# A change to a kernel

A Trainium2 kernel in raw Bass. Each change is traced through the code before it is run; then its result is given, and at the end why.

## The inputs

From the reference program:

~~~python
D_MODEL = 1024
BATCH = 1
SEQ = 256
DEPTH = 2
CHUNK = 64
BLOCK = 128
N_META = 16
PAD_FRONT = BLOCK - N_META
HEAD_DIM = 64
SB_WIDTH = D_MODEL // 2
SB_HEADS = SB_WIDTH // HEAD_DIM
RWKV_WIDTH = D_MODEL // 2
RWKV_HEADS = RWKV_WIDTH // HEAD_DIM
DECAY_RANK = max(32, round(1.8 * D_MODEL ** 0.5 / 32) * 32)
AAA_RANK = max(32, round(1.8 * D_MODEL ** 0.5 / 32) * 32)
MV_RANK = max(32, round(1.3 * D_MODEL ** 0.5 / 32) * 32)
GATE_RANK = max(32, round(0.6 * D_MODEL ** 0.8 / 32) * 32)
RWKV_COLS = 3 * RWKV_WIDTH + DECAY_RANK + AAA_RANK + GATE_RANK
RWKV_SPLITS = (RWKV_WIDTH, RWKV_WIDTH + DECAY_RANK, 2 * RWKV_WIDTH + DECAY_RANK,
               3 * RWKV_WIDTH + DECAY_RANK, 3 * RWKV_WIDTH + DECAY_RANK + AAA_RANK)
RWKV_GN_EPS = 64e-5
SWA_Q_HEADS = 8
SWA_KV_HEADS = 2
SWA_GROUPS = SWA_Q_HEADS // SWA_KV_HEADS
SWA_WIDTH = SWA_Q_HEADS * HEAD_DIM
SWA_KV_WIDTH = SWA_KV_HEADS * HEAD_DIM
WINDOW = 128
WINDOW_CHUNKS = WINDOW // CHUNK
N_BRANCH = 3
~~~

The reference program's inputs, by name, type and shape:

~~~text
x: float32 [1, 256, 1024]
meta_tokens: float32 [16, 1024]
rel_bias: float32 [32, 8]
norm_mix: float32 [2, 1024]
w_in: float32 [2, 1024, 7200]
tshift_mu: float32 [2, 1824]
rwkv_w0: float32 [2, 512]
rwkv_w2: float32 [2, 64, 512]
rwkv_a0: float32 [2, 512]
rwkv_a2: float32 [2, 64, 512]
rwkv_g2: float32 [2, 160, 512]
rwkv_k_k: float32 [2, 512]
rwkv_k_a: float32 [2, 512]
rwkv_r_k: float32 [2, 8, 64]
rwkv_ln_g: float32 [2, 512]
rwkv_ln_b: float32 [2, 512]
vres_mu: float32 [1, 1024]
vres_w1: float32 [1, 1024, 32]
vres_w2: float32 [1, 32, 512]
vres_b: float32 [1, 512]
sinks: float32 [2, 8]
w_proj_a: float32 [2, 512, 1024]
w_proj_b: float32 [2, 512, 1024]
w_proj_c: float32 [2, 512, 1024]
w_out: float32 [2, 1024, 1024]
norm_ffn: float32 [2, 1024]
dense_w_gate: float32 [1, 1024, 3584]
dense_w_up: float32 [1, 1024, 3584]
dense_w_down: float32 [1, 3584, 1024]
moe_router: float32 [1, 1024, 8]
moe_w_gate: float32 [1, 8, 1024, 3584]
moe_w_up: float32 [1, 8, 1024, 3584]
moe_w_down: float32 [1, 8, 3584, 1024]
norm_final: float32 [1024]
~~~

## The kernel

This version passes the check below. Parts that the changes do not touch are left out, as marked.

~~~python
from contextlib import ExitStack
import numpy as np
import concourse.bass as bass
from concourse import mybir
F32 = mybir.dt.float32
F32R = mybir.dt.float32r
I32 = mybir.dt.int32
U32 = mybir.dt.uint32
ALU = mybir.AluOpType
ACT = mybir.ActivationFunctionType
AX = mybir.AxisListType
P = 128
D = 1024
KT = D // P
SEQ, META = 256, 16
T = SEQ + META
DEPTH = 2
HD = 64
HALF = D // 2
NP_ = HALF // P
CH = 64
PADC = 48
TP = T + PADC
NCH = TP // CH
# ... lines 25 to 27 left out
NE = 8
SLOTS = 128
PASSES = -(-SEQ // SLOTS)
N_IN = 7200
COL_R, COL_W, COL_K, COL_V, COL_A, COL_G = 1536, 2048, 2112, 2624, 3136, 3200
COL_CQ, COL_CK, COL_GATE = 3360, 3872, 4128
NBUCKET = 32
LINE = 336
LINE_TOP = T - 1
RING = 3
DENSE_BLOCKS = (range(0, 4), range(4, FG))
EPS = 1e-6
GN_EPS = 64e-5
DECAY_SCALE = -float(np.exp(-0.5))
QS = HD ** -0.5
# ... lines 43 to 49 stand in the diff
NCONST = _at
PARAM_COLS = {}
_at = 0
for _n, _w in (("norm_mix", KT), ("norm_ffn", KT), ("mu_r", 4), ("mu_k", 4), ("mu_v", 4), ("mu_wa", 1),
               ("mu_g0", 1), ("mu_g1", 1), ("w0", 4), ("a0", 4), ("k_k", 4), ("k_a", 4), ("r_k", 4),
               ("ln_g", 4), ("ln_b", 4), ("vres_mu", KT), ("vres_b", 4), ("sink", 4), ("sink_meta", 2),
               ("norm_final", KT)):
    PARAM_COLS[_n] = (_at, _w)
    _at += _w
NPARAM = _at
# ... lines 60 to 66 stand in the diff
for _f in range(FG):
    MOE_ORDER += [("g", _f), ("u", _f)]
    if _f:
        MOE_ORDER.append(("d", _f - 1))
MOE_ORDER.append(("d", FG - 1))
# ... lines 72 to 99 left out
def build_trunk(nc, x, meta, weights, experts, router, w2, a2, g2, vw1, vw2, rel_bias, consts, params, out):
# ... lines 101 to 105 left out
    for l_, name, _ in chunks:
# ... lines 107 to 113 left out
    line = nc.dram_tensor("bias_line", (NE, CH, LINE), F32, kind="Internal").ap()
    with ExitStack() as ctx:
        def sb(name, shape, dt=F32):
            return ctx.enter_context(nc.sbuf_tensor(name, shape, dt))
        sems = {}
        def S(name):
            if name not in sems:
                sems[name] = ctx.enter_context(nc.semaphore(name))
            return sems[name]
        def at(name, l, i):
            assert 0 <= i < PER_LAYER[name], name
            return l * PER_LAYER[name] + i + 1
# ... lines 126 to 149 left out
        egc = sb("egc", [P, NP_, NCH])
        small = sb("small", [P, 64])
# ... lines 152 to 154 left out
        area1 = sb("area1", [P, 2 * 3 * 2048])
        at2 = -(-nc.sbuf_base // 32) * 32
        area2 = sb("area2", [P, 12544])
# ... lines 158 to 167 left out
        PS = ctx.enter_context(nc.psum_tensor("PS", [P, 8, 512], F32))
        def C(name, lo=0, n=None):
            o, w = CONST_COLS[name]
            return cst[:, o + lo:o + (w if n is None else lo + n)]
# ... lines 172 to 174 left out
        def carve(area, specs):
            got, o = [], 0
            for shape in specs:
                n = int(np.prod(shape))
                v = area[:, o:o + n]
                if len(shape) == 2:
                    v = v.rearrange("p (a b) -> p a b", b=shape[1])
                if len(shape) == 3:
                    v = v.rearrange("p (a b c) -> p a b c", b=shape[1], c=shape[2])
                got.append(v)
                o += n
            assert o <= area.shape[1], (o, area.shape)
            return got
        (xin,) = carve(area1, [(3, D)])
# ... lines 189 to 214 stand in the diff
            lo, hi = N_TILES * u // N_UNITS[l], N_TILES * (u + 1) // N_UNITS[l]
            return range(lo, lo + 2), range(lo + 2, hi)
        n_linked = {}
        def link(eng, ins, name):
            n_linked[name] = n_linked.get(name, 0) + 1
# ... lines 220 to 222 left out
        stage_no = dict.fromkeys(ENGINES, 0)
# ... lines 224 to 229 left out
        def bc(v, shape, axis):
            return v.unsqueeze(axis).broadcast_to(shape)
# ... lines 232 to 249 left out
        def split_stage(work, first, count, events, done=0):
# ... lines 251 to 264 left out
        def for_all_experts(eng, body, before=None):
# ... lines 266 to 282 left out
        def _(sp):
            def bias_tables():
# ... lines 285 to 287 left out
                def toeplitz(dst, head0, r0, rows, unit_step, units, n):
                    src = bass.AP(tensor=line.tensor, offset=head0 * CH * LINE + r0,
# ... lines 290 to 300 left out
            for i, (l, name, width) in enumerate(chunks):
# ... lines 302 to 310 left out
                for half in range(2):
                    o = CHUNK_AT[(l, name)] + half * P * 4 * width
                    src = weights[o:o + P * 4 * width].rearrange("(p n) -> p n", p=P)
# ... lines 314 to 320 left out
        def _(pe):
# ... lines 322 to 386 left out
            for l in range(DEPTH):
# ... lines 388 to 425 left out
                for h in range(8):
# ... lines 427 to 431 left out
                    mm = lambda o, a, b_: pe.matmul(o, a, b_, start=False, stop=False, skip_group_check=True)
# ... lines 433 to 439 left out
                    pe.matmul(PS[:, b + 1, 144:160], C("ident"), C("negmask", 0, 16), start=False, stop=True,
                              skip_group_check=True).then_inc(S("arg_done"), 1)
# ... lines 442 to 477 left out
                def scores(u):
                    meta_q = u == 4
                    for g in range(2):
                        r = 64 * g
                        for jp in range(1 if meta_q else 2):
                            if meta_q:
                                lhs, o, m = qCm[r:r + 64, :, :].rearrange("p a b -> p (a b)"), 0, 64
                            else:
                                lhs = qCx[r:r + 64, u, 2 * jp:2 * jp + 2, :].rearrange("p a b -> p (a b)")
# ... lines 487 to 553 left out
                pe.wait_ge(S("k_sq"), at("k_sq", l, 0))
                for p in range(4):
                    ins = pe.matmul(PS[:, p, 0:T], C("headones"), DD[:, p, PADC:TP], start=True, stop=True)
                ins.then_inc(S("k_sum"), 1)
                def early_gate(n):
                    if n % 4 == 0:
                        early_bufs[0] = k8(chunk(l, f"E{n // 4}"))
                    if n == 0:
                        pe.wait_ge(S("k_rt"), at("k_rt", l, 0))
# ... lines 563 to 571 left out
                early_gate(0)
                pe.wait_ge(S("b_pr"), at("b_pr", l, 0))
                for p in range(4):
                    ins = pe.matmul(PS[:, 4 + p, 0:T], C("headones"), DD[:, p, PADC:TP], start=True, stop=True)
                ins.then_inc(S("b_sum"), 1)
# ... lines 577 to 665 stand in the diff
                ins.then_inc(S("n_m"), 1)
                pe.wait_ge(S("n_sq"), at("n_sq", l, 0))
                for p in range(4):
                    ins = pe.matmul(PS[:, 4 + p, 0:T], C("headones"), K[:, p, PADC:TP], start=True, stop=True)
                ins.then_inc(S("n_v"), 1)
                end_stage(pe, "pe")
                for b in range(3):
                    for h in range(2 if b else 0):
                        for half in range(2):
                            def before():
# ... lines 676 to 682 left out
                    for half in range(2):
                        def before(d_):
# ... lines 685 to 688 left out
                for h in range(2):
                    for half in range(2):
                        def before():
# ... lines 692 to 697 left out
                if l == 0:
                    for n, block in enumerate(DENSE_BLOCKS):
                        for f in block:
                            for j, nm in enumerate(("DG", "DU")):
                                for half in range(2):
                                    def before():
# ... lines 704 to 751 left out
            def half_products(n, j):
# ... lines 753 to 757 left out
                if kind in "gu":
                    o = PS[:, 2 * (f % 2) + (kind == "u"), :]
                    for i in range(4):
                        k = 4 * half + i
                        x_, w_ = slice(k * SLOTS, (k + 1) * SLOTS), slice(i * 512, (i + 1) * 512)
                        ins = three_products(o, XGH[:, x_], XGL[:, x_], WH[s_][:, w_], WL[s_][:, w_], k == 0, k == KT - 1)
                else:
                    if half == 0:
                        pe.wait_ge(S("e_htl"), n * FG + (f + 1))
                    for i in range(2):
                        q = 2 * half + i
                        for hf in range(2):
                            x_, w_ = slice(q * P, (q + 1) * P), slice(i * D + hf * 512, i * D + hf * 512 + 512)
# ... lines 771 to 773 left out
            def expert_products(pe, e, n, run, last):
# ... lines 775 to 793 left out
                for k in range(KT):
                    bank = (2, 3, 6, 7)[k // 2]
# ... lines 796 to 813 left out
        def _(act):
# ... lines 815 to 858 left out
            def copies(l, n0, dsts, scale=1.0, first=0):
                for i, dst in enumerate(dsts):
                    n = n0 + i
                    act.wait_ge(S("proj_done"), at("proj_done", l, n))
                    src = PS[:, (first + i) % 8, 0:T]
# ... lines 864 to 869 left out
            for l in range(DEPTH):
# ... lines 871 to 917 left out
                for u in range(N_UNITS[l]):
# ... lines 919 to 938 left out
                    if meta_q:
                        act.activation(yC[:, :, 0:META], PS[:, 4, 0:64].rearrange("p (a b) -> p a b", b=META), ACT.Copy).then_inc(S("c_yc"), 1)
# ... lines 941 to 948 left out
                act.activation(PX[0:32, 2, PADC:TP], PX[0:32, 2, PADC:TP], ACT.Sigmoid).then_inc(S("w_in"), 1)
# ... lines 950 to 958 left out
                act.activation(GT[:, :, PADC:TP], PS[:, 0:4, 0:T], ACT.Copy).then_inc(S("w_ev"), 1)
                if l:
                    act.wait_ge(S("v_mm"), 1)
                    act.activation(PX[0:32, 1, PADC:TP], PS[0:32, 4, 0:T], ACT.Copy).then_inc(S("v_ev"), 1)
# ... lines 963 to 967 left out
                act.wait_ge(S("k_sum"), at("k_sum", l, 0))
                act.activation(BN[:, :, PADC:TP], PS[:, 0:4, 0:T], ACT.Sqrt).then_inc(S("k_rt"), 1)
                for i in range(3):
                    act.wait_ge(S("g_done"), 3 * l + i + 1)
                    src = (LWG, LWG, LW)[i]
                    act.activation(DD[:, :, :], src[:, :, :], ACT.Exp, scale=-1.0 if i == 1 else 1.0).then_inc(S("e_done"), 1)
                    for n in ((0, 1, 2), (3, 4, 5), (6, 7))[i]:
# ... lines 975 to 1018 stand in the diff
                high_half(first_split[l])
                act.wait_ge(S("n_e"), at("n_e", l, 0))
                act.activation(K[:, :, PADC:TP], K[:, :, PADC:TP], ACT.Sqrt).then_inc(S("n_s"), 1)
                high_half(first_split[l] + 1)
                end_stage(act, "act")
                act.activation(YH[0][:, :, :], yA[:, :, :], ACT.Copy).then_inc(S("x_hi"), 1)
# ... lines 1025 to 1028 left out
                act.activation(XH[:, 0:4, :], xn[:, 0:4, 1:T + 1], ACT.Copy).then_inc(S("x_hi"), 1)
                act.activation(XH[:, 4:8, :], xn[:, 4:8, 1:T + 1], ACT.Copy).then_inc(S("x_hi"), 1)
                for b, y in ((1, R[:, :, PADC:TP]), (2, yC[:, :, :])):
                    act.activation(YH[b][:, :, :], y, ACT.Copy).then_inc(S("x_hi"), 1)
                def gates(b, h):
                    act.wait_ge(S("w_used"), split_half[(l, f"G{b}{h}")] + 2)
# ... lines 1035 to 1037 left out
                def merged_high(h):
                    act.wait_ge(S("m_sum"), 2 * l + h + 1)
                    act.activation(XH[:, 4 * h:4 * h + 4, :], MG[:, 4 * h:4 * h + 4, :], ACT.Copy).then_inc(S("x_hi"), 1)
# ... lines 1041 to 1087 left out
            def expert_highs(act, e, n, run, last):
# ... lines 1089 to 1091 left out
                def hidden_high(f):
                    act.wait_ge(S("e_ht"), n * FG + (f + 1))
                    act.activation(HTH[f % 2][:, :], PS[:, 6, :], ACT.Copy).then_inc(S("e_hth"), 1)
                def scatter_rows(f):
                    act.wait_ge(S("e_st"), n + 1)
                    act.activation(SELT[:, :], PS[:, 7, 0:SEQ], ACT.Copy).then_inc(S("e_stc"), 1)
# ... lines 1098 to 1111 left out
                act.activation(YE[:, :].rearrange("p (a b) -> p a b", a=2), PS[:, 4:6, :], ACT.Copy).then_inc(S("e_y"), 1)
# ... lines 1113 to 1118 left out
            for_all_experts(act, expert_highs, first_highs)
            end_stage(act, "act")
            norm(DEPTH, 0)
            for t in range(4):
                act.wait_ge(S("out_turned"), t + 1)
# ... lines 1124 to 1141 stand in the diff
                link(dve, ins, "dve_chain")
            tt = lambda o, a_, b_, op: dve.tensor_tensor(o, a_, b_, op)
            dve.memset(xn[:, :, 0:1], 0.0)
            v(dve.memset(egc[:, :, :], 0.0))
            end_stage(dve, "dve")
            def low_half(g):
                dve.wait_ge(S("w_hi"), g + 1)
                tt(WL[g % 3][:, :], ring[position[half_chunk[g]] % RING][:, 2048 * (g % 2):2048 * (g % 2) + 2048],
                   WH[g % 3][:, :].bitcast(F32), ALU.subtract).then_inc(S("w_lo"), 1)
            def norm(l, which, gain):
                dve.wait_ge(S("sum_done"), 2 * l + which + 1)
                dve.tensor_scalar(rstd[:, :], PS[:, 0, 0:T], 1.0 / D, EPS, ALU.mult, ALU.add).then_inc(S("ms_done"), 1)
# ... lines 1154 to 1159 left out
            for l in range(DEPTH):
# ... lines 1161 to 1168 left out
                for h in range(8):
# ... lines 1170 to 1175 left out
                    tt(spA[:, s, :], spA[:, s, :], C("sbmask"), ALU.mult).then_inc(S("sp_done"), 1)
# ... lines 1177 to 1183 left out
                for u in range(5):
# ... lines 1185 to 1190 left out
                    for g in range(2):
# ... lines 1192 to 1194 left out
                        src = PS[:, g, 0:2 * n].rearrange("p (a b) -> p a b", a=2)
# ... lines 1196 to 1201 left out
                    o, _ = PARAM_COLS["sink_meta" if meta_q else "sink"]
# ... lines 1203 to 1251 left out
                tt(DD[:, :, TR], KK[:, :, TR], KK[:, :, TR], ALU.mult).then_inc(S("k_sq"), 1)
                dve.wait_ge(S("k_sum"), at("k_sum", l, 0))
# ... lines 1254 to 1260 left out
                ins.then_inc(S("b_pr"), 1)
                dve.wait_ge(S("k_rt"), at("k_rt", l, 0))
# ... lines 1263 to 1266 left out
                dve.wait_ge(S("b_sum"), at("b_sum", l, 0))
# ... lines 1268 to 1270 left out
                dve.wait_ge(S("e_done"), at("e_done", l, 0))
                dve.tensor_copy(egc[:, :, :], DD[:, :, :].rearrange("p a (c q) -> p a c q", q=CH)[:, :, :, CH - 1])
                v(tt(R[:, :, :], R[:, :, :], DD[:, :, :], ALU.mult))
                tt(LW[:, :, :], LWG[:, :, :], LW[:, :, :], ALU.subtract).then_inc(S("g_done"), 1)
                dve.wait_ge(S("e_done"), at("e_done", l, 1))
                tt(AI[:, :, :], AI[:, :, :], DD[:, :, :], ALU.mult)
                v(tt(K[:, :, :], K[:, :, :], DD[:, :, :], ALU.mult))
                dve.memset(small[:, 61:62], 0.0).then_inc(S("g_done"), 1)
                dve.wait_ge(S("e_done"), at("e_done", l, 2))
                v(tt(KK[:, :, :], KK[:, :, :], DD[:, :, :], ALU.mult))
# ... lines 1281 to 1322 stand in the diff
                dve.wait_ge(S("n_v"), at("n_v", l, 0))
                dve.tensor_scalar(K[:, :, TR], PS[:, 4:8, 0:T], 1.0 / HD, GN_EPS, ALU.mult, ALU.add).then_inc(S("n_e"), 1)
                dve.wait_ge(S("n_s"), at("n_s", l, 0))
                v(dve.reciprocal(K[:, :, TR], K[:, :, TR]))
                v(tt(Y[:, :, TR], Y[:, :, TR], K[:, :, TR], ALU.mult))
                for p in range(4):
                    ins = dve.tensor_scalar(Y[:, p, TR], Y[:, p, TR], prm_col(l, "ln_g", p), prm_col(l, "ln_b", p), ALU.mult, ALU.add)
# ... lines 1330 to 1333 left out
                def operand_low(n, lo, x_, hi):
                    dve.wait_ge(S("x_hi"), 7 * l + n)
                    tt(lo, x_, hi.bitcast(F32), ALU.subtract).then_inc(S("x_lo"), 1)
# ... lines 1337 to 1345 left out
                def gated(b, h):
# ... lines 1347 to 1356 left out
                    if b == 2:
                        dve.memset(small[:, 55:56], 0.0).then_inc(S("m_sum"), 1)
# ... lines 1359 to 1419 left out
            for t in range(2):
                sel, gate = MR[:, 16 + 8 * t:24 + 8 * t], MR[:, 32 + 8 * t:40 + 8 * t]
                one, two = MR[:, 48:56], MR[:, 56:64]
# ... lines 1423 to 1448 left out
            def expert_hidden(dve, e, n, run, last):
                steps = 4
# ... lines 1451 to 1510 left out
def constant_array():
    c = np.zeros((P, NCONST), np.float32)
    def put(name, v):
        o, w = CONST_COLS[name]
        assert v.shape[1] == w
        c[:v.shape[0], o:o + w] = v
    i = np.arange(P)
    row, col = i[:, None], i[None, :]
    head = (row // HD) == (col // HD)
    put("ident", row == col)
    put("ones", np.ones((P, P)))
    put("headones", head)
    put("negsuffix", -1.0 * (row >= col))
    put("negones", -np.ones((P, P)))
    put("negmask", -1e30 * (row >= col))
    put("before", row < col)
    sb = np.ones((P, 432))
    sb[:, 0:P] = row < col
# ... lines 1529 to 1543 stand in the diff
    put("iota8", np.tile(np.arange(NE)[None], (P, 1)))
    n = np.maximum(LINE_TOP - np.arange(LINE), 0)
    large = 16 + (np.log(np.maximum(n, 1).astype(np.float32) / np.float32(16)) / np.float32(np.log(8.0)) * np.float32(16)).astype(np.int32)
    bucket = np.where(n < 16, n, np.minimum(large, NBUCKET - 1))
    put("bucket", np.arange(NBUCKET)[:, None] == bucket[None])
    return c
def parameter_array(a):
    out = np.zeros((DEPTH, P, NPARAM), np.float32)
    for l in range(DEPTH):
        def put(name, v):
            o, w = PARAM_COLS[name]
            out[l, :v.shape[0], o:o + w] = v
# ... lines 1556 to 1577 left out
def weight_array(a):
    out = np.empty(NWEIGHT, np.float32)
    for l, name, width in CHUNKS:
        w_in = a["w_in"][l]
        columns = dict(Aq=0, Ak=512, Av=1024, Ckv=COL_CK, Br=COL_R, Bk=COL_K, Bv=COL_V, E0=COL_GATE, E1=COL_GATE + 512)
# ... lines 1583 to 1616 left out
def kernel(**inputs):
# ... lines 1618 to 1626 left out
    for name, a in given:
        arrays[f"in_{name}"] = a
        args.append(nc.dram_tensor(f"in_{name}", a.shape, mybir.dt.from_np(a.dtype), kind="ExternalInput").ap())
    args.append(nc.dram_tensor("out_0", (1, SEQ, D), F32, kind="ExternalOutput").ap())
# ... lines 1631 to 1633 left out
~~~

## The check

Each version is built for the chip and then run in the instruction-level simulator with its race detector on. The run must end, and the outputs must be finite and agree with the reference within bounds. A version can fail by a data race, a semaphore race, a deadlock, NaN or inf, wrong values, a read of memory that it has not written, or a refusal by the build. The simulator fills memory that was never written with NaN and refuses most reads of bytes that still belong to an earlier tile. The race detector takes semaphore waits and drains, with what follows from them, as order. Queue order serves between TensorE's matmuls and transposes, except in the row-tile case below; on another engine it does not order a compute instruction's write after an earlier compute instruction's read, whatever the distance. It also counts as data races, when nothing orders them, two engines on one PSUM bank and 32-partition quadrant, reads included; two matmuls from different row tiles of one tiling mode into one bank and quadrant; and two Pool instructions in which different Q7 cores both read or both write the same 16 partitions, the cores being counted from each operand's start partition. A wait on an engine's compute instruction covers its earlier compute instructions. Most reads of SBUF or PSUM bytes last written under another tensor's name are refused, padding included.

## Change 1, to the kernel above

~~~diff
--- before.py
+++ after.py
@@ -43,7 +43,7 @@
 CONST_COLS = {}
 _at = 0
 for _n, _w in (("ident", P), ("ones", P), ("headones", P), ("negsuffix", P), ("negones", P), ("negmask", P),
-               ("before", P), ("sbmask", 432), ("level", 6 * P), ("strict", P), ("bd", P), ("incl", CH),
+               ("before", P), ("sbmask", 432), ("level", 6 * CH), ("turned", CH), ("causal", 2 * CH),
                ("stack", CH), ("reset", TP), ("iota", 2 * P), ("iota8", NE), ("bucket", LINE)):
     CONST_COLS[_n] = (_at, _w)
     _at += _w
@@ -60,7 +60,7 @@
 PER_LAYER = dict(
     sq_done=2, proj_done=32, proj_copied=32, z_done=8, sp_done=8, arg_done=8, at_done=8, ya_done=4,
     ya_copied=4, c_z=5, c_m=5, c_e=5, c_p=5, c_t=5, c_tc=5, c_y=5, c_yc=5, c_vt=1, c_vtc=1, w_mm=3, w_ev=3,
-    w_in=1, k_sq=1, k_sum=1, k_rt=1, b_pr=1, b_sum=1, e_done=3, r_bd=5, r_kr=5, r_open=1, n_m=1,
+    w_in=1, k_sq=1, k_sum=1, k_rt=1, b_pr=1, b_sum=1, e_done=3, n_m=1,
     n_d=1, n_sq=1, n_v=1, n_e=1, n_s=1, m_s=6, m_read=6,
 )
 MOE_ORDER = []
@@ -189,26 +189,34 @@
         qA, kA, vA, uA, spA, atA, qCm, qCx, kC, vC = carve(
             area1, [(8, T), (4, 384), (3, 512), (2, 432), (2, 432), (2, 432), (4, META), (NXC, 4, CH), (T,), (T,)])
         vW, sC, mC, pTC, pTm = carve(area1, [(4, P), (4, 144), (32,), (4, P), (4, P)])
-        Bbd, Hbd, BT, HT, TT, TI, PW, NTb, M2bd = carve(area1, [(4, P)] * 9)
-        AA, Vst, Xst, Ust, KR, state0, state1 = carve(area1[:, 9 * 512:], [(8, CH), (4, CH), (4, CH), (4, CH), (8, CH), (4, CH), (4, CH)])
+        def chunk_set(i):
+            return carve(area1[:, i * 11 * 256:(i + 1) * 11 * 256], [(4, 2, CH), (4, 2, CH), (2, 4, CH), (2, 4, CH), (4, CH), (4, CH), (4, CH)])
+        BA, HA, NV, BHT, TI, TT, XW = zip(*[chunk_set(i) for i in range(2)])
+        Xst, Ust, state0, state1 = carve(area1[:, 2 * 11 * 256:], [(4, CH)] * 4)
         states = state0, state1
         EG = area1[:, area1.shape[1] - KT * T:].rearrange("p (a b) -> p a b", b=T)
-        assert area1.shape[1] - KT * T >= 9 * 512 + 36 * CH
-        R, K, V, LW, G, AI, KK, DD, GT = carve(area2, [(4, TP)] * 9)
+        assert area1.shape[1] - KT * T >= 26 * 256
+        R, KK, DD, K, V, LW, G, AI, GT = carve(area2, [(4, TP)] * 9)
+        RK = area2[:, 0:2 * 4 * TP].rearrange("p (x a t) -> p x a t", x=2, t=TP)
         (PX,) = carve(area2[:, 9 * 4 * TP:], [(3, TP)])
         Y, BN = LW, G
         (_, MG, SG, TMP) = carve(area2, [(4, TP), (KT, T), (KT, T), (4, T)])
         (_, _, HF, SF) = carve(area2, [(KT, T), (16, T), (16, T), (4, T)])
         (SQ,) = carve(area2, [(KT, T)])
         LWG, SV = G, KK
-        SQ_v = area2[:, 6 * 4 * TP:6 * 4 * TP + KT * T].rearrange("p (a b) -> p a b", b=T)
+        SQ_v = area2[:, 4 * TP:4 * TP + KT * T].rearrange("p (a b) -> p a b", b=T)
         (_, hnT, MS, MH, SEL, SELT, YE, MR) = carve(
             area2, [(KT, T), (2, D), (512,), (512,), (4, SLOTS), (SEQ,), (D,), (192,)])
         ostage = area2[:, 0:2 * D].rearrange("p (a n) -> p a n", a=2)
-        STREAM = dict(mm=1, tt=1, t=1, ti=5, ttc=5, lv=5, cp=1, p=5, pw=5, d=5, x=1, xc=1, u=1, uc=1,
-                      y=1, yc=1, s=1, st=1, tr=1, vc=1)
-        def W(name, s_, l, c, i=0):
-            return S(f"r{s_}_{name}"), (l * NCH + c) * STREAM[name] + i + 1
+        LAST = (3, 5, 5, 5, 5)
+        def earlier(l, c, per_chunk):
+            return l * sum(per_chunk(q) for q in range(NCH)) + sum(per_chunk(q) for q in range(c))
+        def nth(l, c):
+            return earlier(l, c, lambda q: 1) + 1
+        def nth_level(l, c, w):
+            return earlier(l, c, lambda q: LAST[q]) + w
+        def nth_rows(l, c, w):
+            return earlier(l, c, lambda q: LAST[q] - 1) + w
         N_TILES = 15
         N_UNITS = (5, 4)
         def unit_tiles(l, u):
@@ -577,89 +585,109 @@
                 for n in range(1, 8):
                     early_gate(n)
                 end_stage(pe, "pe")
-                def signal(ins, name, s_):
-                    ins.then_inc(S(f"r{s_}_{name}"), 1)
                 heads = slice(0, HD), slice(HD, P)
+                def both(bank, col, lhs, rhs, n=CH, first=None, start=True):
+                    for p in range(4):
+                        for r in heads:
+                            ins = pe.matmul(PS[r, bank, n * p + col:n * p + col + n], lhs[r, p], rhs(r, p),
+                                            start=start if first is None else first and p == 0, stop=True, skip_group_check=True)
+                    return ins
+                def columns(c):
+                    return slice(c * CH, (c + 1) * CH)
+                def products_b(c):
+                    s_, cc = c % 2, columns(c)
+                    if c >= 2:
+                        pe.wait_ge(S("r_yc"), nth(l, c - 2))
+                    both(2 + s_, 0, KK[:, :, cc], lambda r, p: AI[r, p, cc])
+                    both(2 + s_, 256, V[:, :, cc], lambda r, p: C("stack")[r, :]).then_inc(S("r_n"), 1)
+                    both(0, 0, AI[:, :, cc], lambda r, p: RK[r, :, p, cc], 2 * CH).then_inc(S("r_b"), 1)
+                def products_h(c):
+                    cc = columns(c)
+                    if c >= 2:
+                        pe.wait_ge(S("r_state"), earlier(l, c - 2, lambda q: q < NCH - 1) + 1)
+                    both(1, 0, K[:, :, cc], lambda r, p: RK[r, :, p, cc], 2 * CH).then_inc(S("r_h"), 1)
+                def turn_rows(c):
+                    cc = columns(c)
+                    pe.wait_ge(S("r_bc"), nth(l, c))
+                    both(0, 0, AI[:, :, cc], lambda r, p: C("stack")[r, :])
+                    both(0, 256, K[:, :, cc], lambda r, p: C("stack")[r, :]).then_inc(S("r_t"), 1)
+                def level_product(c, w):
+                    s_ = c % 2
+                    if w == 1:
+                        pe.wait_ge(S("r_open_t"), nth(l, c))
+                    else:
+                        pe.wait_ge(S("r_ti"), nth_rows(l, c, w - 1))
+                    both(2 + s_, 0, BA[s_][:, :, 1, :], lambda r, p: TI[s_][r, p, :]).then_inc(S("r_p"), 1)
+                def level_update(c, w):
+                    s_ = c % 2
+                    pe.wait_ge(S("r_x"), nth_level(l, c, w))
+                    if w < LAST[c]:
+                        both(4 + s_, 0, TT[s_], lambda r, p: XW[s_][r, p, :], first=w == 1).then_inc(S("r_di"), 1)
+                    if w > 1:
+                        pe.wait_ge(S("r_tt"), nth_level(l, c, w - 1))
+                    both(6 + s_, 0, XW[s_], lambda r, p: TT[s_][r, p, :], first=w == 1).then_inc(S("r_dt"), 1)
+                def right_side(c):
+                    s_, cc = c % 2, columns(c)
+                    pe.wait_ge(S("r_hm"), nth(l, c))
+                    if c + 1 < NCH:
+                        pe.wait_ge(S("r_hc"), nth(l, c + 1))
+                    if c:
+                        pe.wait_ge(S("r_state"), earlier(l, c - 1, lambda q: q < NCH - 1) + 1)
+                        both(1, 0, KK[:, :, cc], lambda r, p: states[c % 2][r, p, :], first=True)
+                    both(1, 0, HA[s_][:, :, 1, :], lambda r, p: NV[s_][r, 1, p, :], first=c == 0).then_inc(S("r_r"), 1)
+                def solve(c):
+                    s_ = c % 2
+                    pe.wait_ge(S("r_rc"), nth(l, c))
+                    pe.wait_ge(S("r_tt"), nth_level(l, c, LAST[c]))
+                    if c + 1 < NCH:
+                        pe.wait_ge(S("r_tc"), nth(l, c + 1))
+                    both(0, 0, TT[s_], lambda r, p: Xst[r, p, :]).then_inc(S("r_u"), 1)
+                def state_step(c):
+                    s_ = c % 2
+                    pe.wait_ge(S("r_uc"), nth(l, c))
+                    if c < NCH - 1:
+                        both(1, 0, BHT[s_][:, 0], lambda r, p: Ust[r, p, :], first=True)
+                        both(1, 0, BHT[s_][:, 1], lambda r, p: NV[s_][r, 1, p, :], first=False).then_inc(S("r_s"), 1)
+                def outputs(c):
+                    s_, cc = c % 2, columns(c)
+                    if c:
+                        both(0, 0, states[c % 2], lambda r, p: R[r, p, cc], first=True)
+                    both(0, 0, NV[s_][:, 1], lambda r, p: HA[s_][r, p, 0, :], first=c == 0)
+                    pe.wait_ge(S("r_bm"), nth(l, c))
+                    both(0, 0, Ust, lambda r, p: BA[s_][r, p, 0, :], first=False).then_inc(S("r_y"), 1)
                 for c in range(NCH):
-                    pairs = lambda s_: (2 * s_, 2 * s_ + 1)
-                    cc = slice(c * CH, (c + 1) * CH)
-                    state = states[c % 2]
-                    def pair_products(s_):
-                        if s_ == 0:
-                            pe.wait_ge(S("r_bd"), at("r_bd", l, c))
-                            pe.wait_ge(S("r_kr"), at("r_kr", l, c))
-                        if c:
-                            pe.wait_ge(*W("st", s_, l, c - 1))
-                            pe.wait_ge(*W("yc", s_, l, c - 1))
-                        b0 = 4 * s_
-                        for j, p in enumerate(pairs(s_)):
-                            kr = KR[:, 2 * p:2 * p + 2, :]
-                            pe.matmul(PS[:, b0, 256 * j:256 * j + P], Bbd[:, p, :], kr, start=True, stop=True)
-                            pe.matmul(PS[:, b0, 256 * j + P:256 * j + 256], Hbd[:, p, :], kr, start=True, stop=True)
-                            for r in heads:
-                                pe.matmul(PS[r, b0 + 2, j * CH:(j + 1) * CH], V[r, p, cc], C("stack")[r, :], start=True, stop=True)
-                            pe.transpose(PS[:, b0 + 1, j * P:(j + 1) * P], Bbd[:, p, :], C("ident"))
-                            ins = pe.transpose(PS[:, b0 + 1, 256 + j * P:256 + (j + 1) * P], Hbd[:, p, :], C("ident"))
-                        signal(ins, "mm", s_)
-                    def turn_inverse(s_):
-                        pe.wait_ge(*W("tt", s_, l, c))
-                        for j, p in enumerate(pairs(s_)):
-                            ins = pe.transpose(PS[:, 4 * s_ + 3, j * P:(j + 1) * P], TT[:, p, :], C("ident"))
-                        signal(ins, "t", s_)
-                    def level_product(s_, w):
-                        pe.wait_ge(*W("lv", s_, l, c, w))
-                        pe.wait_ge(*W("ti", s_, l, c, w))
-                        if w == 0:
-                            pe.wait_ge(*W("vc", s_, l, c))
-                        for j, p in enumerate(pairs(s_)):
-                            ins = pe.matmul(PS[:, 4 * s_ + 2, j * P:(j + 1) * P], NTb[:, p, :], TI[:, p, :], start=True, stop=True)
-                        signal(ins, "p", s_)
-                    def level_update(s_, w):
-                        pe.wait_ge(*W("pw", s_, l, c, w))
-                        if w:
-                            pe.wait_ge(*W("ttc", s_, l, c, w - 1))
-                        for j, p in enumerate(pairs(s_)):
-                            if w < 4:
-                                pe.matmul(PS[:, 4 * s_ + 1, j * P:(j + 1) * P], TT[:, p, :], PW[:, p, :], start=True, stop=True)
-                            ins = pe.matmul(PS[:, 4 * s_ + 3, j * P:(j + 1) * P], PW[:, p, :], TT[:, p, :], start=True, stop=True)
-                        signal(ins, "d", s_)
-                    def right_side(s_):
-                        pe.wait_ge(*W("cp", s_, l, c))
-                        for j, p in enumerate(pairs(s_)):
-                            o = PS[:, 4 * s_ + 2, j * CH:(j + 1) * CH]
-                            for r in heads:
-                                pe.matmul(o[r], KK[r, p, cc], state[r, p, :], start=True, stop=False, skip_group_check=True)
-                            ins = pe.matmul(o, M2bd[:, p, :], Vst[:, p, :], start=False, stop=True, skip_group_check=True)
-                        signal(ins, "x", s_)
-                    def solve(s_):
-                        pe.wait_ge(*W("xc", s_, l, c))
-                        pe.wait_ge(*W("ttc", s_, l, c, 4))
-                        for j, p in enumerate(pairs(s_)):
-                            ins = pe.matmul(PS[:, 4 * s_ + 3, j * CH:(j + 1) * CH], TT[:, p, :], Xst[:, p, :], start=True, stop=True)
-                        signal(ins, "u", s_)
-                    def outputs(s_):
-                        pe.wait_ge(*W("uc", s_, l, c))
-                        for j, p in enumerate(pairs(s_)):
-                            o = PS[:, 4 * s_, j * CH:(j + 1) * CH]
-                            pe.matmul(o, BT[:, p, :], Ust[:, p, :], start=True, stop=False, skip_group_check=True)
-                            ins = pe.matmul(o, HT[:, p, :], Vst[:, p, :], start=False, stop=True, skip_group_check=True)
-                        signal(ins, "s", s_)
-                        for j, p in enumerate(pairs(s_)):
-                            o = PS[:, 4 * s_ + 1, j * CH:(j + 1) * CH]
-                            for r in heads:
-                                pe.matmul(o[r], state[r, p, :], R[r, p, cc], start=True, stop=False, skip_group_check=True)
-                            for r in heads:
-                                pe.matmul(o[r], Vst[r, p, :], AA[r, 2 * p + 1, :], start=False, stop=False, skip_group_check=True)
-                            for r in heads:
-                                ins = pe.matmul(o[r], Ust[r, p, :], AA[r, 2 * p, :], start=False, stop=True, skip_group_check=True)
-                        signal(ins, "y", s_)
-                    steps = [pair_products, turn_inverse]
-                    for w in range(5):
-                        steps += [lambda s_, w=w: level_product(s_, w), lambda s_, w=w: level_update(s_, w)]
-                    steps += [right_side, solve, outputs]
-                    for step in steps:
-                        for s_ in range(2):
-                            step(s_)
+                    products_b(c)
+                    if c >= 2:
+                        level_product(c - 1, 4)
+                    products_h(c)
+                    if c >= 2:
+                        level_update(c - 1, 4)
+                        level_product(c - 1, 5)
+                    turn_rows(c)
+                    if c >= 2:
+                        level_update(c - 1, 5)
+                    level_product(c, 1)
+                    if c:
+                        right_side(c - 1)
+                    level_update(c, 1)
+                    if c:
+                        solve(c - 1)
+                    level_product(c, 2)
+                    if c:
+                        state_step(c - 1)
+                    level_update(c, 2)
+                    if c:
+                        outputs(c - 1)
+                    level_product(c, 3)
+                    level_update(c, 3)
+                level_product(NCH - 1, 4)
+                level_update(NCH - 1, 4)
+                level_product(NCH - 1, 5)
+                level_update(NCH - 1, 5)
+                right_side(NCH - 1)
+                solve(NCH - 1)
+                state_step(NCH - 1)
+                outputs(NCH - 1)
                 end_stage(pe, "pe")
                 for p in range(4):
                     ins = pe.matmul(PS[:, p, 0:T], C("headones"), Y[:, p, PADC:TP], start=True, stop=True)
@@ -975,44 +1003,60 @@
                         act.wait_ge(S("eg_done"), 8 * l + n + 1)
                         act.activation(EG[:, n, :], PS[:, n % 4, 0:T], ACT.Copy).then_inc(S("eg_copied"), 1)
                 end_stage(act, "act")
+                def rows4(bank, lo=0):
+                    return PS[:, bank, lo:lo + 256].rearrange("p (a b) -> p a b", a=4)
+                def copied_b(c):
+                    s_ = c % 2
+                    act.wait_ge(S("r_n"), nth(l, c))
+                    act.activation(NV[s_][:, :, :, :].rearrange("p x a b -> p (x a b)"), PS[:, 2 + s_, :], ACT.Copy).then_inc(S("r_nc"), 1)
+                    act.wait_ge(S("r_b"), nth(l, c))
+                    act.activation(BA[s_][:, :, :, :].rearrange("p a x b -> p (a x b)"), PS[:, 0, :], ACT.Copy).then_inc(S("r_bc"), 1)
+                def copied_h(c):
+                    s_ = c % 2
+                    act.wait_ge(S("r_h"), nth(l, c))
+                    act.activation(HA[s_][:, :, :, :].rearrange("p a x b -> p (a x b)"), PS[:, 1, :], ACT.Copy).then_inc(S("r_hc"), 1)
+                def copied_rows(c):
+                    s_ = c % 2
+                    act.wait_ge(S("r_t"), nth(l, c))
+                    act.activation(BHT[s_][:, :, :, :].rearrange("p x a b -> p (x a b)"), PS[:, 0, :], ACT.Copy).then_inc(S("r_tc"), 1)
+                def copied_update(c, w):
+                    s_ = c % 2
+                    if w < LAST[c]:
+                        act.wait_ge(S("r_di"), nth_rows(l, c, w))
+                        act.activation(TI[s_][:, :, :], rows4(4 + s_), ACT.Copy).then_inc(S("r_ti"), 1)
+                    act.wait_ge(S("r_dt"), nth_level(l, c, w))
+                    act.activation(TT[s_][:, :, :], rows4(6 + s_), ACT.Copy).then_inc(S("r_tt"), 1)
+                def copied_right(c):
+                    act.wait_ge(S("r_r"), nth(l, c))
+                    act.activation(Xst[:, :, :], rows4(1), ACT.Copy, scale=-1.0).then_inc(S("r_rc"), 1)
+                def copied_solution(c):
+                    act.wait_ge(S("r_u"), nth(l, c))
+                    act.activation(Ust[:, :, :], rows4(0), ACT.Copy).then_inc(S("r_uc"), 1)
+                def copied_output(c):
+                    act.wait_ge(S("r_y"), nth(l, c))
+                    act.activation(Y[:, :, c * CH:(c + 1) * CH], rows4(0), ACT.Copy).then_inc(S("r_yc"), 1)
                 for c in range(NCH):
-                    cc = slice(c * CH, (c + 1) * CH)
-                    def copy(name, s_, o, src, scale=1.0):
-                        act.activation(o[:, 2 * s_:2 * s_ + 2, :], src.rearrange("p (a b) -> p a b", a=2), ACT.Copy, scale=scale)\
-                            .then_inc(S(f"r{s_}_{name}"), 1)
-                    def keys_rows(s_):
-                        act.wait_ge(*W("mm", s_, l, c))
-                        copy("vc", s_, Vst, PS[:, 4 * s_ + 2, 0:P])
-                        act.activation(BT[:, 2 * s_:2 * s_ + 2, :], PS[:, 4 * s_ + 1, 0:256].rearrange("p (a b) -> p a b", a=2), ACT.Copy)
-                        act.activation(HT[:, 2 * s_:2 * s_ + 2, :], PS[:, 4 * s_ + 1, 256:512].rearrange("p (a b) -> p a b", a=2), ACT.Copy)
-                    def turned(s_):
-                        act.wait_ge(*W("t", s_, l, c))
-                        copy("ti", s_, TI, PS[:, 4 * s_ + 3, 0:256])
-                    def update(s_, w):
-                        act.wait_ge(*W("d", s_, l, c, w))
-                        if w < 4:
-                            copy("ti", s_, TI, PS[:, 4 * s_ + 1, 0:256])
-                        copy("ttc", s_, TT, PS[:, 4 * s_ + 3, 0:256])
-                    def right(s_):
-                        act.wait_ge(*W("x", s_, l, c))
-                        copy("xc", s_, Xst, PS[:, 4 * s_ + 2, 0:P], -1.0)
-                    def solved(s_):
-                        act.wait_ge(*W("u", s_, l, c))
-                        copy("uc", s_, Ust, PS[:, 4 * s_ + 3, 0:P])
-                    def result(s_):
-                        act.wait_ge(*W("y", s_, l, c))
-                        act.activation(Y[:, 2 * s_:2 * s_ + 2, cc], PS[:, 4 * s_ + 1, 0:P].rearrange("p (a b) -> p a b", a=2), ACT.Copy)\
-                            .then_inc(S(f"r{s_}_yc"), 1)
+                    copied_b(c)
+                    copied_h(c)
+                    if c >= 2:
+                        copied_update(c - 1, 4)
+                    copied_rows(c)
+                    if c >= 2:
+                        copied_update(c - 1, 5)
                     if c:
-                        for s_ in range(2):
-                            act.wait_ge(*W("y", s_, l, c - 1))
-                    kr = KR[:, :, :].rearrange("p (a b) c -> p a b c", b=2)
-                    act.activation(kr[:, :, 0, :], KK[:, :, cc], ACT.Copy)
-                    act.activation(kr[:, :, 1, :], R[:, :, cc], ACT.Copy).then_inc(S("r_kr"), 1)
-                    steps = [keys_rows, turned] + [lambda s_, w=w: update(s_, w) for w in range(5)] + [right, solved, result]
-                    for step in steps:
-                        for s_ in range(2):
-                            step(s_)
+                        copied_right(c - 1)
+                    copied_update(c, 1)
+                    if c:
+                        copied_solution(c - 1)
+                    copied_update(c, 2)
+                    if c:
+                        copied_output(c - 1)
+                    copied_update(c, 3)
+                copied_update(NCH - 1, 4)
+                copied_update(NCH - 1, 5)
+                copied_right(NCH - 1)
+                copied_solution(NCH - 1)
+                copied_output(NCH - 1)
                 end_stage(act, "act")
                 act.wait_ge(S("n_d"), at("n_d", l, 0))
                 act.activation(K[:, :, PADC:TP], Y[:, :, PADC:TP], ACT.Square).then_inc(S("n_sq"), 1)
@@ -1124,18 +1168,15 @@
                 act.activation(ostage[:, t // 2, 512 * (t % 2):512 * (t % 2) + 512], PS[:, 1 + t, :], ACT.Copy).then_inc(S("out_copied"), 1)
         @block.gpsimd
         def _(pool):
-            mask4 = bc(C("bd").rearrange("p (a b) -> p a b", a=2), [P, 4, 2, CH], 1)
-            def block_diagonal(o, src):
-                return pool.tensor_tensor(o[:, :, :].rearrange("p a (b c) -> p a b c", b=2), bc(src, [P, 4, 2, CH], 2), mask4, ALU.mult)
             for l in range(DEPTH):
-                pool.wait_ge(S("r_open"), at("r_open", l, 0))
                 for c in range(NCH):
-                    cc = slice(c * CH, (c + 1) * CH)
-                    if c:
-                        for s_ in range(2):
-                            pool.wait_ge(*W("mm", s_, l, c - 1))
-                    block_diagonal(Bbd, AI[:, :, cc])
-                    block_diagonal(Hbd, K[:, :, cc]).then_inc(S("r_bd"), 1)
+                    s_ = c % 2
+                    pool.wait_ge(S("r_bc"), nth(l, c))
+                    pool.tensor_tensor(BA[s_][:, :, 0, :], BA[s_][:, :, 0, :], bc(C("causal", 0, CH), [P, 4, CH], 1), ALU.mult)\
+                        .then_inc(S("r_bm"), 1)
+                    pool.wait_ge(S("r_hc"), nth(l, c))
+                    pool.tensor_tensor(HA[s_][:, :, :, :], HA[s_][:, :, :, :],
+                                       bc(C("causal").rearrange("p (x b) -> p x b", x=2), [P, 4, 2, CH], 1), ALU.mult).then_inc(S("r_hm"), 1)
         @block.vector
         def _(dve):
             def v(ins):
@@ -1281,42 +1322,42 @@
                 v(tt(BN[:, :, TR], V[:, :, TR], PS[:, 4:8, 0:T], ALU.mult))
                 v(dve.memset(states[0][:, :, :], 0.0))
                 end_stage(dve, "dve")
-                dve.memset(small[:, 57:58], 0.0).then_inc(S("r_open"), 1)
-                mask = lambda m_, n: bc(m_.rearrange("p (a b) -> p a b", a=2), [P, n, 2, CH], 1)
-                wide = lambda x_: bc(x_, [P, x_.shape[1], 2, CH], 2)
-                two = lambda x_, s_: x_[:, 2 * s_:2 * s_ + 2, :].rearrange("p a (b c) -> p a b c", b=2)
+                level = lambda w: bc(C("level", w * CH, CH), [P, 4, CH], 1)
+                one = bc(C("stack"), [P, 4, CH], 1)
+                rows4 = lambda bank: PS[:, bank, 0:256].rearrange("p (a b) -> p a b", a=4)
+                def open_inverse(c):
+                    s_ = c % 2
+                    dve.wait_ge(S("r_nc"), nth(l, c))
+                    v(tt(TI[s_][:, :, :], NV[s_][:, 0], level(0), ALU.mult))
+                    tt(TI[s_][:, :, :], TI[s_][:, :, :], one, ALU.add)
+                    dve.wait_ge(S("r_bc"), nth(l, c))
+                    v(tt(TT[s_][:, :, :], BA[s_][:, :, 1, :], bc(C("turned"), [P, 4, CH], 1), ALU.mult))
+                    tt(TT[s_][:, :, :], TT[s_][:, :, :], one, ALU.add).then_inc(S("r_open_t"), 1)
+                def power(c, w):
+                    s_ = c % 2
+                    dve.wait_ge(S("r_p"), nth_level(l, c, w))
+                    ins = tt(XW[s_][:, :, :], rows4(2 + s_), level(w), ALU.mult)
+                    if w == 1:
+                        v(ins)
+                        ins = tt(XW[s_][:, :, :], XW[s_][:, :, :], one, ALU.add)
+                    ins.then_inc(S("r_x"), 1)
+                def new_state(c):
+                    dve.wait_ge(S("r_s"), earlier(l, c, lambda q: q < NCH - 1) + 1)
+                    old, new = states[c % 2], states[(c + 1) % 2]
+                    v(tt(new[:, :, :], old[:, :, :], rows4(1), ALU.add))
+                    tt(new[:, :, :], new[:, :, :], bc(egc[:, :, c], [P, 4, CH], 2), ALU.mult).then_inc(S("r_state"), 1)
                 for c in range(NCH):
-                    first = lambda s_: PS[:, 4 * s_, :].rearrange("p (j m x q) -> p j m x q", j=2, m=2, x=2)
-                    def signal(ins, name, s_):
-                        ins.then_inc(S(f"r{s_}_{name}"), 1)
-                    def level_mask(s_, w):
-                        signal(tt(two(NTb, s_), wide(first(s_)[:, :, 0, 0, :]), mask(C("level", (w + 1) * P, P), 2), ALU.mult), "lv", s_)
-                    def start(s_):
-                        dve.wait_ge(*W("mm", s_, l, c))
-                        v(tt(two(TT, s_), wide(first(s_)[:, :, 0, 0, :]), mask(C("level", 0, P), 2), ALU.mult))
-                        t2 = TT[:, 2 * s_:2 * s_ + 2, :]
-                        signal(tt(t2, bc(C("ident"), [P, 2, P], 1), t2, ALU.subtract), "tt", s_)
-                        level_mask(s_, 0)
-                    def operands(s_):
-                        tt(two(M2bd, s_), wide(first(s_)[:, :, 1, 0, :]), mask(C("strict"), 2), ALU.mult)
-                        signal(tt(AA[:, 4 * s_:4 * s_ + 4, :].rearrange("p (j m) q -> p j m q", m=2), first(s_)[:, :, :, 1, :],
-                                  bc(bc(C("incl"), [P, 2, CH], 1), [P, 2, 2, CH], 1), ALU.mult), "cp", s_)
-                    def power(s_, w):
-                        dve.wait_ge(*W("p", s_, l, c, w))
-                        signal(tt(PW[:, 2 * s_:2 * s_ + 2, :], bc(C("ident"), [P, 2, P], 1),
-                                  PS[:, 4 * s_ + 2, 0:256].rearrange("p (a b) -> p a b", a=2), ALU.subtract), "pw", s_)
-                        if w < 4:
-                            level_mask(s_, w + 1)
-                    def new_state(s_):
-                        dve.wait_ge(*W("s", s_, l, c))
-                        old, new = [x_[:, 2 * s_:2 * s_ + 2, :] for x_ in (states[c % 2], states[(c + 1) % 2])]
-                        v(tt(new, old, PS[:, 4 * s_, 0:P].rearrange("p (a b) -> p a b", b=CH), ALU.add))
-                        signal(tt(new, new, bc(egc[:, 2 * s_:2 * s_ + 2, c], [P, 2, CH], 2), ALU.mult), "st", s_)
-                    steps = [start] + [lambda s_: power(s_, 0), operands] + [lambda s_, w=w: power(s_, w) for w in range(1, 5)]
-                    steps += [new_state]
-                    for step in steps:
-                        for s_ in range(2):
-                            step(s_)
+                    open_inverse(c)
+                    if c >= 2:
+                        power(c - 1, 4)
+                        power(c - 1, 5)
+                    power(c, 1)
+                    power(c, 2)
+                    if c:
+                        new_state(c - 1)
+                    power(c, 3)
+                power(NCH - 1, 4)
+                power(NCH - 1, 5)
                 end_stage(dve, "dve")
                 dve.wait_ge(S("n_m"), at("n_m", l, 0))
                 dve.scalar_tensor_tensor(Y[:, :, TR], PS[:, 0:4, 0:T], -1.0 / HD, Y[:, :, TR], ALU.mult, ALU.add).then_inc(S("n_d"), 1)
@@ -1529,15 +1570,14 @@
     sb[:, T:T + P] = row < col
     sb[:, 416:432] = (row < col)[:, 0:16]
     put("sbmask", sb)
-    rs, cs = row % CH, col % CH
+    rs, cs = row % CH, np.arange(CH)[None, :]
     level = []
     for v in range(6):
         b = 1 << v
-        level.append(head & (rs // (2 * b) == cs // (2 * b)) & (rs // b % 2 == 0) & (cs // b % 2 == 1))
+        level.append(-1.0 * ((rs // (2 * b) == cs // (2 * b)) & (rs // b % 2 == 1) & (cs // b % 2 == 0)))
     put("level", np.concatenate(level, 1))
-    put("strict", head & (rs < cs))
-    put("bd", head)
-    put("incl", (row % CH) <= np.arange(CH)[None, :])
+    put("turned", -1.0 * ((rs // 2 == cs // 2) & (rs % 2 == 0) & (cs % 2 == 1)))
+    put("causal", np.concatenate([rs <= cs, rs < cs], 1))
     put("stack", (row % CH) == np.arange(CH)[None, :])
     put("reset", np.tile((np.arange(TP) % CH != 0)[None], (P, 1)))
     put("iota", np.tile(np.arange(2 * P)[None], (P, 1)))
~~~

### Trace

1. The diff, in order.
 - Constants: `level` shrinks to 6*64 columns; `strict`, `bd`, `incl` go; `turned` (64) and `causal` (128) come.
 - `PER_LAYER` loses `r_bd`, `r_kr`, `r_open`.
 - Carves: two chunk sets BA, HA, NV, BHT, TI, TT, XW in area1, then Xst, Ust, two states; area2 order becomes R, KK, DD, K, V, LW, G, AI, GT; `RK` spans R and KK; `SQ_v` moves to 4*TP; counters `nth`, `nth_level`, `nth_rows`, with `LAST = (3, 5, 5, 5, 5)`.
 - TensorE: 64x64 products through `both` into banks 0 to 7, with chunk c-1 interleaved into chunk c.
 - ScalarE: copies out of banks 0, 1, 2+s, 4+s, 6+s.
 - Pool: masks BA's x=0 half and all of HA.
 - VectorE: `open_inverse`, `power`, `new_state`.
 - Constant array: new masks.

2. Carve sizes. One set is 512*4 + 256*3 = 2816 = 11*256 elements. Two sets are 5632, and four [4,64] areas end at 6656 = 26*256. EG starts at 12288 - 2176 = 10112, so the assert holds. R ends at 1280 and KK is 1280 to 2560, so `RK[r, :, p, cc]` gives R then KK, [64, 2, 64]. `SQ_v` is 1280 to 3456, inside KK and DD, the same named buffers as before. Padding is written in left-out lines.

3. Masks. `rs` is [128,1] and `cs` [1,64], so each level is [128,64]; six make 384, `causal` makes 128, and `turned` 64. Widths match `put`. BA has rows j and columns i; `causal` keeps j <= i, then j < i. NV's first half has rows i and columns j, and level 0 keeps odd rows with even columns, negated; `turned` is its transpose. These agree.

4. Does masking after the level product change the value? At level w, TI is block diagonal of size 2^w, so N·T in an (odd, even) block uses only N of that block. Masking afterwards gives the same block. For w=1 the identity is added to XW and `first` clears the bits, giving T + TX; for w>1 XW stays without the identity and TX is added to the bank. Chunk 0 has real rows 48 to 63, an aligned block of 16, so levels 0 to 3 cover it.

5. Row tiles. `both` uses rows 0:64 into PSUM partitions 0:64, and rows 64:128 into 64:128. Do different row tiles share a bank and quadrant? Their quadrants are {0,1} and {2,3}, so no. With `first`, only p=0 clears the bits on its own quadrants; p=1 to 3 find them clear and overwrite. The Trainium skill's PSUM page describes this idiom, with disjoint columns.

6. Bank 0. Order: `r_b`, `r_bc`, `turn_rows` (waits `r_bc`), `r_t`, `r_tc`, `solve(c-1)` (waits `r_tc` of c), `r_uc`, `outputs(c-1)` after `state_step` waited `r_uc`, `r_yc`, `products_b(c+1)` waits `r_yc` of c-1. For c=1 there is no `r_yc` wait: what closes `copied_rows(0)`? `level_product(0,2)` waits `r_ti` value 1, a later ScalarE increment, which covers it.

7. Bank 1. `products_h(2)` waits `r_state` >= 1; `right_side(c-1)` waits `r_hc` of c. `right_side(4)` has no such wait, but `r_hm` comes from Pool after `r_hc` of 4. For layer 1, `earlier(1,3,...)+1` = 4+3+1 = 8, matching four increments a layer. Closed.

8. Counters. `r_p` order is chunk 0: 1,2,3; chunk 1: 4,5,6, then 7,8 in iteration 2; chunk 2: from 9. `nth_level(0,2,1)` = 3+5+1 = 9. `r_ti`: two for chunk 0, four for each later chunk; `nth_rows(0,1,1)` = 3. Each name is incremented by one engine in that sequence, so no wait is met by a foreign increment.

9. Cyclic waits. In iteration 2, TensorE runs b(2), lp(1,4), h(2), lu(1,4), lp(1,5), turn(2). ScalarE runs b, h, update(1,4), rows. VectorE runs open(2), power(1,4), power(1,5). Each wait points to something already issued; `r_yc` of 0 is from iteration 1. No cycle appears.

10. XW, TI and TT as SBUF data. XW: `power(c,w)` waits `r_p` of the same level, which follows `level_update(c,w-1)` on TensorE, so its reads are finished. TI: ScalarE writes after `r_di`, and `level_product` waits `r_ti`. TT: ScalarE writes it in `copied_update` after the TI copy:
 `act.activation(TT[s_][:, :, :], rows4(6 + s_), ACT.Copy).then_inc(S("r_tt"), 1)`.
 The reader is `level_update`:
 `pe.wait_ge(S("r_x"), nth_level(l, c, w))`, then `both(4 + s_, 0, TT[s_], ...)`, and only then `pe.wait_ge(S("r_tt"), nth_level(l, c, w - 1))`.
 The first `both` reads TT as its stationary operand ahead of the `r_tt` wait. Does another wait cover it?

11. Layer 0, c=0, w=2. 2 < LAST[0]=3, so the first `both` runs. TensorE's waits so far: `r_bc` 1, `r_open_t` 1, `r_x` 1, `r_ti` 1 in `level_product(0,2)`, `r_x` 2. `r_ti` 1 is on the TI copy, which precedes the TT copy on ScalarE and does not cover it. `r_x` 2 comes from `power(0,2)`, which waits `r_p` 2, given after the same `r_ti` 1; VectorE's earlier waits on ScalarE are `r_nc` and `r_bc`, older still. The state and output steps that would wait on later ScalarE work are guarded by `if c`. Thus the write of TT[0] at level 1 and the TensorE read of TT[0] at level 2 have no order between them.

12. Do other trips show it? For c>=1, w=2: `state_step` waits `r_uc`, incremented after `copied_update(c,1)`, which covers it. For c>=1, w=3: `outputs(c-1)` waits `r_bm` from Pool, and `level_product(c,3)` waits `r_ti` of level 2; neither covers the level 2 TT copy, so it is open again. For w=4, `r_x` follows `open_inverse` of the next chunk, whose `r_nc` is later than `copied_update(c,3)`: covered. The gap is real in each layer.

13. Pool. `BA[..., 0, :]` is masked in place while others read `BA[..., 1, :]`: separate bytes. `outputs` waits `r_bm`; `right_side` waits `r_hm`. Both masks start at partition 0 over all 128, and Pool touches no PSUM. Closed.

14. Weighing. Sizes, masks, banks 0 and 1, counters and wait order hold. The one fault is the stationary read of TT placed before its `r_tt` wait, first met at layer 0, chunk 0, level 2. It is unordered on every schedule, whatever the timing, and a late copy would also give stale values. The forecast is a data race report on TT between ScalarE and TensorE.

Verdict before the run: it fails with a data race (chance of passing: 4 in 100).

### Result

The version failed with a data race.

~~~text
RaceCondition: Single-core race (core 0)
READ(area1) without proper synchronization with prior op WRITE(area1) which is Activation instruction #168, but this READ is only synchronized with Activation instructions through #167.
Prior Instruction I-11752 : ACT Activation wait:S[r_dt]>=1 out=[dt.float32@area1_set+2304:[[12288, 128], [1, 256]]] in=[dt.float32@PS_set+3072:[[4096, 128], [1, 256]], 0, 1, 0] func=ActivationFunctionType.Copy  update:S[r_tt]++1
Current Instruction I-1770 :  PE Matmult wait:S[r_x]>=2 out=[dt.float32@PS_set+2048:[[4096, 64], [1, 64]]] in=[dt.float32@area1_set+2560:[[12288, 64], [1, 64]], dt.float32@area1_set+2304:[[12288, 64], [1, 64]]] start_tensor_calc=False stop_tensor_calc=True tile_size=(64, 64) tile_position=(0, 0) 
~~~

## Trying a fix

Steps 10 and 11 already found this fault. The write I-11752, Activation #168, waits `r_dt` >= 1; the read I-1770 carries only `r_x` >= 2 and is ordered through #167. Offset 2304 is TT[0]. The repair needs `r_tt` waited for before the first `both` of `level_update`.

~~~diff
--- before.py
+++ after.py
@@ -622,8 +622,8 @@
                     s_ = c % 2
                     pe.wait_ge(S("r_x"), nth_level(l, c, w))
+                    if w > 1:
+                        pe.wait_ge(S("r_tt"), nth_level(l, c, w - 1))
                     if w < LAST[c]:
                         both(4 + s_, 0, TT[s_], lambda r, p: XW[s_][r, p, :], first=w == 1).then_inc(S("r_di"), 1)
-                    if w > 1:
-                        pe.wait_ge(S("r_tt"), nth_level(l, c, w - 1))
                     both(6 + s_, 0, XW[s_], lambda r, p: TT[s_][r, p, :], first=w == 1).then_inc(S("r_dt"), 1)
                 def right_side(c):
~~~

Both products now read TT after the previous level's copy, in every chunk and layer. No count changes, and no cycle arises: that copy needs only `r_dt` of the previous level, which TensorE has already issued. Level 1 keeps `r_open_t`. Banks 0 to 7, both chunk sets and the states recount as ordered. The remaining risk is a second fault in left-out lines that use the reordered area2, or wrong values that the early stop hid. Chance of passing: 80 in 100.

The patched version passed the check.

The run confirms that raising the `r_tt` wait closes the race and that no second fault lay behind it in the simulator; the patched version was not run on a chip. The patch cures the fault: the wait now stands before both reads of TT. No part of the change is given up, and the only overlap lost is the first `both` starting before the TT copy is done. The printed lines show no other place to mend.

## Why change 1 failed

The rule comes from the check's text: semaphore waits and drains, with what follows from them, give order, and a wait on an engine's compute instruction covers that instruction and the engine's earlier compute instructions, not its later ones. Before the change `level_update` waited on `ttc` ahead of both matmuls when `if w:` held.

A chip is exposed too: the Trainium skill's architecture page says engines synchronize only through semaphores, so TensorE may read old or half-written TT. Whether timing would hide it is not run.

The trace in hindsight. The forecast was right. Steps 10 and 11 decided it.

Step 12 is false in part: "For w=4, `r_x` follows `open_inverse` of the next chunk" and "covered". That holds for chunks 1 to 3. Chunk 4 is the last, so no `open_inverse` follows: `power(NCH - 1, 4)` runs after `power(c, 3)`, and `level_product` waits only for the level 3 TI copy. Since 4 < LAST[4]=5, that read of TT is unordered as well.

The message names only the chunk 0 read; the further trips are not run as reports. The patched version's wait covers them too, and its pass closes the remaining doubts for the simulator only.

To carry over. When a step issues several instructions that read one operand, check that the first read is ordered after the operand's last write by another engine, by its own wait or by another wait that covers that write, and that an earlier increment from the writing engine is not taken to cover a later copy. Repeat this for the first and last trips, where the waits of a neighbouring chunk are missing.
